# A change to a kernel

A Trainium2 kernel in Tile. Each change is traced through the code before it is run; then its result is given, and at the end why.

## The inputs

From the reference program:

~~~python
D_MODEL = 2048
BATCH = 1
SEQ = 512
DEPTH = 1
D_SSM = D_MODEL // 2
D_ATT = D_MODEL - D_SSM
SSM_HEADDIM = 64
SSM_HEADS = D_SSM // SSM_HEADDIM
SSM_GROUPS = 2
SSM_HPG = SSM_HEADS // SSM_GROUPS
SSM_STATE = 128
CONV_WIDTH = 4
CHUNK = 128
D_CONV = D_SSM + 2 * SSM_GROUPS * SSM_STATE
ATT_HEADDIM = 64
ATT_HEADS = D_ATT // ATT_HEADDIM
ATT_KV_HEADS = 2
ATT_QPK = ATT_HEADS // ATT_KV_HEADS
WINDOW = 128
D_KV = ATT_KV_HEADS * ATT_HEADDIM
PEER_HEADS = 8
PEER_KEYS = 128
PEER_EXPERTS = PEER_KEYS * PEER_KEYS
PEER_TOPK = 16
PEER_QDIM = 256
PEER_HALF = PEER_QDIM // 2
PEER_TOKEN_BLOCK = 128
N_MOD = 6
ALPHA = (2.0 * DEPTH) ** 0.25
BETA = (8.0 * DEPTH) ** -0.25
EPS = 1e-5
SPLIT_IDX = (D_SSM,
             D_SSM + D_CONV,
             D_SSM + D_CONV + SSM_HEADS,
             D_SSM + D_CONV + SSM_HEADS + D_ATT,
             D_SSM + D_CONV + SSM_HEADS + D_ATT + D_KV)
D_IN = SPLIT_IDX[-1] + D_KV
kernel_name = "hybrid_ssd_swa_peer_deepnorm_adaln"
~~~

## The kernel

This version passes the check below. Parts that the changes do not touch are left out, as marked.

~~~python
import math
from contextlib import ExitStack
import numpy as np
import concourse.bass as bass
import concourse.tile as tile
from concourse import mybir
from concourse.masks import make_identity
F32 = mybir.dt.float32
F32R = mybir.dt.float32r
BF16 = mybir.dt.bfloat16
I32 = mybir.dt.int32
U32 = mybir.dt.uint32
AF = mybir.ActivationFunctionType
ALU = mybir.AluOpType
AX = mybir.AxisListType
PSUM = bass.MemoryType.PSUM
P = 128
S = 512
D = 2048
NK = D // P
NB = S // P
H = 16
ALPHA = 2.0 ** 0.25
EPS = 1e-5
NEG = -1.0e30
LOW = -3.0e38
GB = 1
T0 = GB * P
ND = NB - GB
NT = S - T0
U0 = 9
U1 = 112
C_C = 0
C_BADA = 16
C_CW = C_BADA + 64
C_CB = C_CW + 48
C_D = C_CB + 12
C_GS = C_D + 8
C_GA = C_GS + 8
C_L1G = C_GA + 8
C_L1B = C_L1G + 16
NCOL = C_L1B + 16
def make_plan():
    plan = [[] for _ in range(P)]
    def spread(kind, b, steps, t0, t1):
        done = 0
        for i in range(t0, t1):
            want = -(-steps * (i + 1 - t0) // (t1 - t0))
            plan[i].append((kind, b, want - done))
            done = want
# ... lines 51 to 60 left out
class Tags:
    def __init__(self, pool, default=2, **bufs):
        self.pool, self.default, self.bufs, self.alias = pool, default, bufs, {}
    def tile(self, shape, dt, name, tag):
        tag = self.alias.get(tag, tag)
        return self.pool.tile(shape, dt, name=name, tag=tag, bufs=self.bufs.get(tag, self.default))
def body(ctx, tc, I, out, dbg=None):
    nc = tc.nc
    V, A, G, T = nc.vector, nc.scalar, nc.gpsimd, nc.tensor
    def dump(name, ap):
        if dbg is not None and name in dbg:
            nc.sync.dma_start(dbg[name], ap)
    const = ctx.enter_context(tc.tile_pool(name="const", bufs=1))
    hp = ctx.enter_context(tc.tile_pool(name="hp", bufs=1))
    cols = const.tile([P, NCOL], F32, name="cols")
    nc.sync.dma_start(cols, I["cols"])
    smallr = const.tile([P, 48], F32, name="smallr")
    nc.scalar.dma_start(smallr, I["small"].to_broadcast([P, 48]))
    ident = const.tile([P, P], F32, name="ident")
    make_identity(nc, ident)
    ones = const.tile([P, P], F32, name="ones")
    G.memset(ones, 1.0)
    triu = const.tile([P, P], F32, name="triu")
    G.affine_select(triu, ones, pattern=[[1, P]], compare_op=ALU.is_ge, fill=0.0, base=0, channel_multiplier=-1)
    iota = const.tile([P, P], F32, name="iota")
    G.iota(iota, pattern=[[1, P]], base=0, channel_multiplier=0, allow_small_or_imprecise_dtypes=True)
    iotab = const.tile([P, P], BF16, name="iotab")
    V.tensor_copy(iotab, iota)
    shift1 = const.tile([P, 16], F32, name="shift1")
    scale1 = const.tile([P, 16], F32, name="scale1")
    shift2 = const.tile([P, 16], F32, name="shift2")
    scale2 = const.tile([P, 16], F32, name="scale2")
    cs = const.tile([P, 16], F32, name="cs")
# ... lines 94 to 99 left out
    ct_ = const.tile([P, 16], F32, name="ct_")
    ch = const.tile([P, 16], F32, name="ch")
    V.tensor_scalar(ch, cols[:, C_C:C_C + 16], 0.5, None, ALU.mult)
    A.activation(ct_, ch, AF.Tanh)
    V.scalar_tensor_tensor(cs, ct_, 1.0, ch, ALU.add, ALU.mult)
    def split(st, raw, shape, tag, gain=None):
        hi = st.tile(shape, F32R, name="hi", tag=tag + "hi")
        lo = st.tile(shape, F32R, name="lo", tag=tag + "lo")
        return hi, lo, split_into(hi, lo, raw, gain)
    def split_into(hi, lo, raw, gain=None):
        if gain is None:
            A.copy(hi, raw)
            return V.tensor_tensor(lo, raw, hi.bitcast(F32), ALU.subtract)
        else:
            A.activation(hi, raw, AF.Copy, scale=gain)
            return V.scalar_tensor_tensor(lo, raw, gain, hi.bitcast(F32), ALU.mult, ALU.subtract)
    def mm3(ps, lh, ll, rh, rl, start, stop):
        T.matmul(ps, lh, rh, start=start, stop=False)
        T.matmul(ps, lh, rl, start=False, stop=False)
        T.matmul(ps, ll, rh, start=False, stop=stop)
    def rsq(pool, v, n, scale, tag):
        b = pool.tile([P, n], F32, name="rb", tag=tag + "b")
        t = pool.tile([P, n], F32, name="rt", tag=tag + "t")
        w = pool.tile([P, n], F32, name="rw", tag=tag + "w")
        V.tensor_scalar(b, v, scale, EPS, ALU.mult, ALU.add)
        A.sqrt(w, b)
        V.reciprocal(t, w)
        V.tensor_tensor(w, t, t, ALU.mult)
        V.tensor_tensor(w, w, b, ALU.mult)
        V.tensor_scalar(w, w, -0.5, 1.5, ALU.mult, ALU.add)
        V.tensor_tensor(t, t, w, ALU.mult)
        return t
    def ada(st, ps, ac, m, slot, dst, plus=None, pieces=((0, 1024), (1024, 1024))):
        for c0, w in pieces:
            n = 1024 // w
            acc = ac.tile([P, w], F32, name="acc", tag="ada")
            for k0 in range(0, 16, n):
                raw = st.tile([P, n, w], F32, name="wa", tag="raw" if (w == 512 and k0 // n % 2) else "rawa")
                nc.sync.dma_start(raw, I["w_ada"][k0 * P:(k0 + n) * P, m * D + c0:m * D + c0 + w].rearrange(
                    "(k p) c -> p k c", p=P))
                for kt in range(k0, k0 + n):
                    if kt == 0:
                        V.tensor_scalar(acc, raw[:, 0, :], cs[:, 0:1], None, ALU.mult)
                    else:
                        V.scalar_tensor_tensor(acc, raw[:, kt - k0, :], cs[:, kt:kt + 1], acc, ALU.mult, ALU.add)
                yield
            if plus is not None:
                pc = ps.tile([P, 512], F32, name="pc", tag="pc")
                for j in range(w // P):
                    T.matmul(pc[:, j:j + 1], acc[:, j * P:(j + 1) * P], ones[:, 0:1], start=True, stop=True)
                d0, dn = c0 // P, w // P
                V.scalar_tensor_tensor(dst[:, d0:d0 + dn], pc[:, :dn], plus,
                                       cols[:, C_BADA + slot * 16 + d0:C_BADA + slot * 16 + d0 + dn], ALU.add, ALU.add)
                continue
            for j in range(w // 512):
                osl = slice(c0 + j * 512, c0 + (j + 1) * 512)
                row = ac.tile([1, 512], F32, name="grow", tag="pre")
                nc.scalar.dma_start(row, I["bg"][slot:slot + 1, osl])
                pc = ps.tile([P, 512], F32, name="pc", tag="pc")
                T.matmul(pc[0:1, :], ones[:, 0:1], acc[:, j * 512:(j + 1) * 512], start=True, stop=True)
                V.tensor_tensor(row, pc[0:1, :], row, ALU.add)
                nc.scalar.dma_start(dst[:, osl], row)
    def run(gen):
        for _ in gen:
            pass
    def pump(gen, n):
        for _ in range(n):
            if next(gen, gen) is gen:
                return
    with ExitStack() as sa:
        st = sa.enter_context(tc.tile_pool(name="stA", bufs=2))
        mx = sa.enter_context(tc.tile_pool(name="mx", bufs=1))
        rt = Tags(sa.enter_context(tc.tile_pool(name="rt", bufs=2)), bT=1, cT=1, xdt=1, btok=1, cbm=1, hst=1, sc=1, sq=1, ada=1)
        ps = Tags(sa.enter_context(tc.tile_pool(name="psA", bufs=2, space=PSUM)), acc=3, m=4, pc=1)
        sst = Tags(st, raw=2, rawa=2)
        win = I["w_in"]
        hhi = hp.tile([P, NK, S], F32R, name="hhi", tag="ahi")
        hlo = hp.tile([P, NK, S], F32R, name="hlo", tag="alo")
        def ada1(q):
            piece = ((q * 512, 512),)
            yield from ada(sst, ps, rt, 1, 1, scale1, 1.0, piece)
            yield from ada(sst, ps, rt, 0, 0, shift1, 0.0, piece)
        def modulate(q):
            for k in range(q * 4, q * 4 + 4):
                xr = rt.tile([P, S], F32, name="xr", tag="t0")
                nc.scalar.dma_start(xr, I["xT"][:, k, :])
                V.tensor_scalar(xr, xr, scale1[:, k:k + 1], shift1[:, k:k + 1], ALU.mult, ALU.add)
                split_into(hhi[:, k, :], hlo[:, k, :], xr)
        def partgemm(src, ps_tile, k0, n):
            raw = sst.tile([P, n, P], F32, name="wi", tag="raw")
            nc.sync.dma_start(raw, src[:, k0:k0 + n, :])
            hi, lo, ins = split(sst, raw, [P, n, P], "w")
            for k in range(n):
                kk = k0 + k
                mm3(ps_tile, hi[:, k, :], lo[:, k, :], hhi[:, kk, :], hlo[:, kk, :], kk == 0, kk == NK - 1)
        def modrest():
            yield from ada(sst, ps, rt, 2, 0, g1s)
            yield from ada(sst, ps, rt, 3, 2, shift2, 0.0)
            yield from ada(sst, ps, rt, 4, 3, scale2, 1.0)
        rest = modrest()
        def colgemm(src, ps_tile, rate):
            for half in range(2):
                partgemm(src, ps_tile, half * 8, 8)
                pump(rest, rate)
        yssd = mx.tile([P, 8, S], F32, name="yssd")
        hcw = mx.tile([P, 60], F32, name="hcw")
        V.tensor_scalar(hcw, cols[:, C_CW:C_CW + 60], 0.5, None, ALU.mult)
        def conv_silu(ci, pst, dst):
            pre = rt.tile([P, S + 3], F32, name="pre", tag="pre")
            G.memset(pre[:, 0:3], 0.0)
            A.copy(pre[:, 3:], pst)
            u = rt.tile([P, S], F32, name="cu", tag="t0")
            V.tensor_scalar(u, pre[:, 0:S], hcw[:, ci * 4:ci * 4 + 1], hcw[:, 48 + ci:49 + ci], ALU.mult, ALU.add)
            for w in range(1, 4):
                V.scalar_tensor_tensor(u, pre[:, w:w + S], hcw[:, ci * 4 + w:ci * 4 + w + 1], u, ALU.mult, ALU.add)
            th = rt.tile([P, S], F32, name="th", tag="t1")
            A.activation(th, u, AF.Tanh)
            V.scalar_tensor_tensor(dst, th, 1.0, u, ALU.add, ALU.mult)
        gt_ = {}
        def group_tiles(g):
            gt_["bT"] = rt.tile([P, S], F32, name="bT", tag="bT")
            gt_["cT"] = rt.tile([P, S], F32, name="cT", tag="cT")
            return [gt_["bT"], gt_["cT"]] + [yssd[:, g * 4 + j, :] for j in range(4)]
        dsts = group_tiles(0)
        kT = mx.tile([P, P + S], F32, name="kT")
        G.memset(kT[:, :P], 0.0)
        run(ada1(0))
        modulate(0)
        wave = [ps.tile([P, 512], F32, name=f"pw{i}", tag="acc" if i < 3 else "m") for i in range(7)]
        for q in range(4):
            ahead = ada1(q + 1) if q < 3 else None
            for i in range(7):
                partgemm(win[i if i < 6 else 12], wave[i], q * 4, 4)
                if q < 3:
                    pump(ahead, 3)
                elif i < 6:
                    conv_silu(i, wave[i], dsts[i])
                else:
                    A.copy(kT[:, P:], wave[i])
            if q < 3:
                run(ahead)
                modulate(q + 1)
        vtok = mx.tile([P, NB, P], F32, name="vtok")
        dt = mx.tile([P, NB, H], F32, name="dt")
        pv = [ps.tile([P, 512], F32, name=f"pv{b}", tag="m") for b in range(NB)]
        for qd in range(4):
            raw = sst.tile([P, 4, 256], F32, name="wv", tag="raw")
            nc.sync.dma_start(raw, I["w_vdt"][:, qd * 4:qd * 4 + 4, :])
            hi, lo, ins = split(sst, raw, [P, 4, 256], "w")
            for b in range(NB):
                for k in range(4):
                    kk = qd * 4 + k
                    sl = slice(b * P, (b + 1) * P)
                    mm3(pv[b][:, :256], hhi[:, kk, sl], hlo[:, kk, sl], hi[:, k, :], lo[:, k, :], kk == 0, kk == NK - 1)
        for b in range(NB):
            A.copy(vtok[:, b, :], pv[b][:, :P])
            V.tensor_tensor(dt[:, b, :], pv[b][:, P:P + H], smallr[:, 0:H], ALU.add)
        sp = [mx.tile([P, NB, H], F32, name=f"sp{i}") for i in range(4)]
        V.tensor_scalar(sp[0], dt, -1.0, None, ALU.mult)
        V.tensor_tensor(sp[0], sp[0], dt, ALU.min)
        A.activation(sp[0], sp[0], AF.Exp)
        V.tensor_scalar(sp[1], sp[0], 2.0, None, ALU.add)
        V.reciprocal(sp[1], sp[1])
        V.tensor_tensor(sp[0], sp[0], sp[1], ALU.mult)
        V.tensor_tensor(sp[1], sp[0], sp[0], ALU.mult)
        V.tensor_scalar(sp[2], sp[1], 2.0 / 17, 2.0 / 15, ALU.mult, ALU.add)
        for n in (13, 11, 9, 7, 5, 3, 1):
            V.tensor_tensor(sp[2], sp[2], sp[1], ALU.mult)
            V.tensor_scalar(sp[2], sp[2], 2.0 / n, None, ALU.add)
        V.tensor_tensor(sp[2], sp[2], sp[0], ALU.mult)
        V.scalar_tensor_tensor(dt, dt, 0.0, sp[2], ALU.max, ALU.add)
        dump("dt", dt)
        an = mx.tile([P, H], F32, name="an")
        A.activation(an, smallr[:, H:2 * H], AF.Exp)
        da = mx.tile([P, NB, H], F32, name="da")
        V.scalar_tensor_tensor(da, dt, -1.0, an[:, None, :].to_broadcast([P, NB, H]), ALU.mult, ALU.mult)
        acol = mx.tile([P, NB, H], F32, name="acol")
        dte = mx.tile([P, NB, H], F32, name="dte")
        cd = mx.tile([P, NB, H], F32, name="cd")
        daf = da.rearrange("p c h -> p (c h)")
        pc = ps.tile([P, 512], F32, name="pc", tag="m")
        T.matmul(pc[:, 0:64], triu, daf, start=True, stop=True)
        T.matmul(pc[:, 64:128], ones, daf, start=True, stop=True)
        V.tensor_copy(acol.rearrange("p c h -> p (c h)"), pc[:, 0:64])
        V.tensor_copy(cd.rearrange("p c h -> p (c h)"), pc[:, 64:128])
        V.tensor_tensor(dte, cd, acol, ALU.subtract)
        A.activation(dte, dte, AF.Exp)
        A.activation(cd, cd, AF.Exp)
        pr = ps.tile([P, 512], F32, name="pr", tag="m")
        for b in range(NB):
            T.matmul(pr[:H, b * P:(b + 1) * P], da[:, b, :], triu, start=True, stop=True)
        asplit = mx.tile([P, S], F32R, name="asplit")
        pick = mx.tile([P, H], F32R, name="pick")
        V.tensor_tensor(pick, ident[:, 0:H], ident[:, 32:32 + H], ALU.add)
        V.tensor_copy(asplit[:48, :], ident[:48, 64:65].to_broadcast([48, S]))
        A.copy(asplit[:H, :], pr[:H, :])
        V.tensor_tensor(asplit[32:32 + H, :], pr[:H, :], asplit[:H, :].bitcast(F32), ALU.subtract)
        for g in range(2):
            xdt = rt.tile([P, NB, S], F32, name="xdt", tag="xdt")
            btok = rt.tile([P, NB, P], F32, name="btok", tag="btok")
            cbm = rt.tile([P, NB, P], F32, name="cbm", tag="cbm")
            hst = rt.tile([P, 3, S], F32, name="hst", tag="hst")
# ... lines 302 to 304 left out
            for i, dst in enumerate(dsts):
                if g == 1:
                    pa = ps.tile([P, 512], F32, name="pa", tag="acc")
                    colgemm(win[6 + i], pa, 3)
                    conv_silu(6 + i, pa, dst)
                if i == 0:
                    continue
                src = bT if i == 1 else dst
                pt = ps.tile([P, 512], F32, name="pt", tag="m")
                for b in range(NB):
                    T.transpose(pt[:, b * P:(b + 1) * P], src[:, b * P:(b + 1) * P], ident)
                if i == 1:
                    V.tensor_copy(btok.rearrange("p c n -> p (c n)"), pt)
                    pcb = ps.tile([P, 512], F32, name="pcb", tag="m")
                    for b in range(NB):
                        sl = slice(b * P, (b + 1) * P)
                        T.matmul(pcb[:, sl], bT[:, sl], cT[:, sl], start=True, stop=True)
                    V.tensor_tensor(cbm, pcb.rearrange("p (c l) -> p c l", l=P),
                                    triu[:, None, :].to_broadcast([P, NB, P]), ALU.mult)
                else:
                    hh = g * 8 + (i - 2) * 2
                    V.tensor_tensor(
                        xdt[:, :, (i - 2) * P:(i - 1) * P].rearrange("p c (r q) -> p c r q", q=64),
                        pt.rearrange("p (c r q) -> p c r q", r=2, q=64),
                        dt[:, :, hh:hh + 2].unsqueeze(3).to_broadcast([P, NB, 2, 64]), ALU.mult)
            for b in range(NB - 1):
                xd = rt.tile([P, S], F32, name="xd", tag="t0")
                V.tensor_tensor(xd.rearrange("p (r q) -> p r q", q=64), xdt[:, b, :].rearrange("p (r q) -> p r q", q=64),
                                dte[:, b, g * 8:g * 8 + 8].unsqueeze(2).to_broadcast([P, 8, 64]), ALU.mult)
                pst = ps.tile([P, 512], F32, name="pst", tag="m")
                T.matmul(pst, btok[:, b, :], xd, start=True, stop=True)
                if b == 0:
                    V.tensor_copy(hst[:, 0, :], pst)
                else:
                    hm = rt.tile([P, S], F32, name="hm", tag="t1")
                    V.tensor_tensor(hm.rearrange("p (r q) -> p r q", q=64),
                                    hst[:, b - 1, :].rearrange("p (r q) -> p r q", q=64),
                                    cd[:, b, g * 8:g * 8 + 8].unsqueeze(2).to_broadcast([P, 8, 64]), ALU.mult)
                    V.tensor_tensor(hst[:, b, :], pst, hm, ALU.add)
            for j in range(4):
                py = ps.tile([P, 512], F32, name="py", tag="m")
                for r in range(2):
                    h = g * 8 + j * 2 + r
                    pa = ps.tile([P, 512], F32, name="par", tag="m")
                    T.matmul(pa, pick[:48, h:h + 1].to_broadcast([48, P]), asplit[:48, :], start=True, stop=True)
                    e = rt.tile([P, S], F32, name="e", tag="e")
                    for b in range(NB):
                        sl = slice(b * P, (b + 1) * P)
                        V.tensor_scalar(e[:, sl], pa[:, sl], acol[:, b, h:h + 1], 0.0, ALU.subtract, ALU.min)
                    A.activation(e, e, AF.Exp)
                    ct = rt.tile([P, 3 * P], F32, name="ct", tag="ct")
                    A.activation(ct, pa[:, P:], AF.Exp)
                    V.tensor_tensor(e, e, cbm.rearrange("p c l -> p (c l)"), ALU.mult)
                    V.tensor_tensor(ct, ct, cT[:, P:], ALU.mult)
                    hs = slice((j * 2 + r) * 64, (j * 2 + r + 1) * 64)
                    for b in range(NB):
                        sl = slice(b * P, (b + 1) * P)
                        T.matmul(py[r * 64:(r + 1) * 64, sl], xdt[:, b, hs], e[:, sl], start=True, stop=b == 0)
                        if b > 0:
                            T.matmul(py[r * 64:(r + 1) * 64, sl], hst[:, b - 1, hs], ct[:, (b - 1) * P:b * P], start=False, stop=True)
                yv = yssd[:, g * 4 + j, :]
                V.scalar_tensor_tensor(yv, yv, cols[:, C_D + g * 4 + j:C_D + g * 4 + j + 1], py, ALU.mult, ALU.add)
        dump("yssd0", yssd)
        yatt = mx.tile([P, 8, S], F32, name="yatt")
        mask = mx.tile([P, 2, 256], F32, name="mask")
        mk1 = mask[:, 1, :]
        G.memset(mk1, 0.0)
        G.affine_select(mk1, mk1, pattern=[[-1, 256]], compare_op=ALU.is_ge, fill=NEG, base=P, channel_multiplier=1)
        G.affine_select(mk1, mk1, pattern=[[1, 256]], compare_op=ALU.is_ge, fill=NEG, base=-1, channel_multiplier=-1)
        G.affine_select(mask[:, 0, :], mk1, pattern=[[1, 256]], compare_op=ALU.is_ge, fill=NEG, base=-P, channel_multiplier=0)
        rsum = mx.tile([P, 8], F32, name="rsum")
        G.memset(rsum, 0.0)
        def square_sum(c, y):
            sq = rt.tile([P, S], F32, name="sq", tag="sq")
            A.activation(sq, y, AF.Square)
            pc = ps.tile([P, 512], F32, name="pq", tag="pc")
            for b in range(NB):
                T.matmul(pc[:, b:b + 1], sq[:, b * P:(b + 1) * P], ones[:, 0:1], start=True, stop=True)
            V.tensor_tensor(rsum[:, c:c + NB], rsum[:, c:c + NB], pc[:, 0:NB], ALU.add)
        for i in range(8):
            pa = ps.tile([P, 512], F32, name="pa", tag="acc")
            colgemm(win[13 + i], pa, 3)
            q = rt.tile([P, S], F32, name="q", tag="t1")
            A.copy(q, pa)
            sc = rt.tile([P, NB, 2, 256], F32, name="sc", tag="xdt" if i % 2 else "sc")
            for b0 in (0, 2):
                pS = [ps.tile([P, 512], F32, name=f"pS{r}", tag="m") for r in range(2)]
                for b in (b0, b0 + 1):
                    for r in range(2):
                        rs = slice(r * 64, (r + 1) * 64)
                        T.matmul(pS[r][:, (b - b0) * 256:(b - b0 + 1) * 256], q[rs, b * P:(b + 1) * P],
                                 kT[rs, b * P:b * P + 256], start=True, stop=True)
                mk = mask if b0 == 0 else mask[:, 1:2, :].to_broadcast([P, 2, 256])
                for r in range(2):
                    V.scalar_tensor_tensor(sc[:, b0:b0 + 2, r, :], pS[r].rearrange("p (b k) -> p b k", b=2), 0.125,
                                           mk, ALU.mult, ALU.add)
            mm = rt.tile([P, NB, 2], F32, name="mm", tag="mm")
            V.tensor_reduce(mm, sc, AX.X, ALU.max)
            snk = smallr[:, 2 * H + 2 * i:2 * H + 2 * i + 2][:, None, :].to_broadcast([P, NB, 2])
            V.tensor_tensor(mm, mm, snk, ALU.max)
            es = rt.tile([P, NB, 2], F32, name="es", tag="es")
            V.tensor_tensor(es, snk, mm, ALU.subtract)
            A.activation(es, es, AF.Exp)
            V.tensor_scalar(mm, mm, -1.0, None, ALU.mult)
            sm = rt.tile([P, NB, 2], F32, name="sm", tag="sm")
            for b in range(NB):
                for r in range(2):
                    A.activation(sc[:, b, r, :], sc[:, b, r, :], AF.Exp, bias=mm[:, b, r:r + 1],
                                 accum_out=sm[:, b, r:r + 1])
            V.tensor_tensor(sm, sm, es, ALU.add)
            V.reciprocal(sm, sm)
            po = ps.tile([P, 512], F32, name="po", tag="m")
            for b in range(NB):
                pp = ps.tile([P, 512], F32, name="pp", tag="m")
                for r in range(2):
                    V.tensor_scalar(sc[:, b, r, :], sc[:, b, r, :], sm[:, b, r:r + 1], None, ALU.mult)
                    for kb in range(2):
                        if b == 0 and kb == 0:
                            continue
                        T.transpose(pp[:, (r * 2 + kb) * P:(r * 2 + kb + 1) * P], sc[:, b, r, kb * P:(kb + 1) * P], ident)
                pT = rt.tile([P, 4, P], F32, name="pT", tag="e")
                if b == 0:
                    A.copy(pT[:, 1, :], pp[:, P:2 * P])
                    A.copy(pT[:, 3, :], pp[:, 3 * P:4 * P])
                else:
                    A.copy(pT.rearrange("p a l -> p (a l)"), pp)
                for r in range(2):
                    od = po[r * 64:(r + 1) * 64, b * P:(b + 1) * P]
                    vs = slice(r * 64, (r + 1) * 64)
                    if b > 0:
                        T.matmul(od, vtok[:, b - 1, vs], pT[:, r * 2, :], start=True, stop=False)
                    T.matmul(od, vtok[:, b, vs], pT[:, r * 2 + 1, :], start=b == 0, stop=True)
            V.tensor_copy(yatt[:, i, :], po)
            square_sum(4, yatt[:, i, :])
        dump("yatt", yatt)
        for i in range(8):
            pa = ps.tile([P, 512], F32, name="pa", tag="acc")
            colgemm(win[21 + i], pa, 3)
            zh = rt.tile([P, S], F32, name="zh", tag="t0")
            th = rt.tile([P, S], F32, name="zt", tag="t1")
            A.activation(zh, pa, AF.Copy, scale=0.5)
            A.activation(th, pa, AF.Tanh, scale=0.5)
            V.scalar_tensor_tensor(th, th, 1.0, zh, ALU.add, ALU.mult)
            V.tensor_tensor(yssd[:, i, :], yssd[:, i, :], th, ALU.mult)
            square_sum(0, yssd[:, i, :])
        run(rest)
        dump("yssd", yssd)
        rms = const.tile([P, 8], F32, name="rms")
        V.tensor_copy(rms, rsq(rt, rsum, 8, 1.0 / 1024, "q"))
        mhi = hp.tile([P, NK, S], F32R, name="mhi", tag="ahi")
        mlo = hp.tile([P, NK, S], F32R, name="mlo", tag="alo")
        for i in range(8):
            split_into(mhi[:, 8 + i, :], mlo[:, 8 + i, :], yatt[:, i, :], cols[:, C_GA + i:C_GA + i + 1])
        for i in range(8):
            split_into(mhi[:, i, :], mlo[:, i, :], yssd[:, i, :], cols[:, C_GS + i:C_GS + i + 1])
    st = Tags(ctx.enter_context(tc.tile_pool(name="st", bufs=2)), raw=3, whi=3, wlo=3)
    keep = ctx.enter_context(tc.tile_pool(name="keep", bufs=1))
    st.alias = {"rawa": "raw"}
    h2t = keep.tile([P, D], F32, name="h2t")
    gacc = keep.tile([P, D], F32, name="gacc")
    exi = keep.tile([P, P], I32, name="exi")
    adot = keep.tile([P, P], F32, name="adot")
    gw0 = keep.tile([P, P], F32, name="gw0")
    with ExitStack() as sb:
        xb = sb.enter_context(tc.tile_pool(name="xb", bufs=1))
        rt = Tags(sb.enter_context(tc.tile_pool(name="rtB", bufs=2)), t1=5)
        ps = Tags(sb.enter_context(tc.tile_pool(name="psB", bufs=2, space=PSUM)), acc=6, m=2)
        g1 = xb.tile([P, D], F32, name="g1")
        nc.scalar.dma_start(g1, g1s[0:1, :].to_broadcast([P, D]))
        xres = xb.tile([P, NB, D], F32, name="xres")
        for b in range(NB):
            nc.scalar.dma_start(xres[:, b, :], I["x"][b * P:(b + 1) * P, :])
        stats = xb.tile([P, NB, 4, 6], F32, name="stats")
        mv = xb.tile([P, NB, 2], F32, name="mv")
        gc = xb.tile([P, 16], F32, name="gc")
        bc = xb.tile([P, 16], F32, name="bc")
        V.tensor_tensor(gc, cols[:, C_L1G:C_L1G + 16], scale2, ALU.mult)
        V.tensor_tensor(bc, cols[:, C_L1B:C_L1B + 16], scale2, ALU.mult)
        V.tensor_tensor(bc, bc, shift2, ALU.add)
        h2hi, h2lo = mhi, mlo
        def norm1(b):
            V.bn_aggr(mv[:, b, :], stats[:, b, :, :])
            rs = rsq(rt, mv[:, b, 1:2], 1, 1.0, "l")
            sl = slice(b * P, (b + 1) * P)
            for q in range(4):
                xq = xres[:, b, q * 512:(q + 1) * 512]
                V.tensor_scalar(xq, xq, mv[:, b, 0:1], rs[:, 0:1], ALU.subtract, ALU.mult)
                pt = ps.tile([P, 512], F32, name="pt", tag="m")
                for k in range(4):
                    T.transpose(pt[:, k * P:(k + 1) * P], xres[:, b, (q * 4 + k) * P:(q * 4 + k + 1) * P], ident)
                hT = rt.tile([P, 4, P], F32, name="hT", tag="hT")
                for k in range(4):
                    kk = q * 4 + k
                    if k < 3:
                        A.activation(hT[:, k, :], pt[:, k * P:(k + 1) * P], AF.Identity,
                                     scale=gc[:, kk:kk + 1], bias=bc[:, kk:kk + 1])
                    else:
                        V.tensor_scalar(hT[:, k, :], pt[:, k * P:(k + 1) * P], gc[:, kk:kk + 1], bc[:, kk:kk + 1],
                                        ALU.mult, ALU.add)
                hi, lo = h2hi[:, q * 4:q * 4 + 4, sl], h2lo[:, q * 4:q * 4 + 4, sl]
                A.copy(hi, hT)
                G.tensor_tensor(lo, hT, hi.bitcast(F32), ALU.subtract)
                if b < GB:
                    pb = ps.tile([P, 512], F32, name="pb", tag="m")
                    for k in range(4):
                        T.transpose(pb[:, k * P:(k + 1) * P], hT[:, k, :], ident)
                    A.copy(h2t[:, q * 512:(q + 1) * 512], pb)
            nc.scalar.dma_start(xns[b], xres[:, b, :])
        for tbs, dc in [(t, d) for t in ((0, 1), (2, 3)) for d in range(4)]:
            dsl = slice(dc * 512, (dc + 1) * 512)
            t1 = {}
            for half in (1, 0):
                pa = {b: ps.tile([P, 512], F32, name=f"po{b}", tag="acc") for b in tbs}
                for q in range(2):
                    raw = st.tile([P, 4, 512], F32, name="wo", tag="raw")
                    nc.sync.dma_start(raw, I["w_out"][dc, half * 2 + q])
                    hl = [split(st, raw[:, 2 * n:2 * n + 2, :], [P, 2, 512], "w") for n in range(2)]
                    for b in tbs:
                        sl = slice(b * P, (b + 1) * P)
                        for k in range(4):
                            kk = half * 8 + q * 4 + k
                            hi, lo = hl[k // 2][:2]
                            mm3(pa[b], mhi[:, kk, sl], mlo[:, kk, sl], hi[:, k % 2, :], lo[:, k % 2, :],
                                q == 0 and k == 0, q == 1 and k == 3)
                for b in tbs:
                    if half == 1:
                        t1[b] = rt.tile([P, 512], F32, name="t1", tag="t1")
# ... lines 532 to 539 left out
    yg = Tags(ctx.enter_context(tc.tile_pool(name="yg", bufs=1)), row=3, gl=2)
    pending, count = [], [0]
    def consume(after):
        n, row = pending.pop(0)
# ... lines 544 to 554 left out
    def fetch(pace, after, lag):
# ... lines 556 to 563 left out
        row = yg.tile([P, D], F32, name="row", tag="row")
        G.tensor_copy(row[:, 0:1], pace)
        G.indirect_dma_start(out=row, out_offset=None, in_=I["u" if n < P else "v"],
                             in_offset=bass.IndirectOffsetOnAxis(ap=exi[:, n % P:n % P + 1], axis=0))
        pending.append((n, row))
    ps = Tags(ctx.enter_context(tc.tile_pool(name="psC", bufs=2, space=PSUM)), acc=6, m=2)
    ps.alias = {"pc": "m"}
    with ExitStack() as sc_:
        sel = sc_.enter_context(tc.tile_pool(name="sel", bufs=1))
        rt = Tags(sc_.enter_context(tc.tile_pool(name="rtC", bufs=2)), best=1, pos=1, gsm=1, pf=1, gq=1, oj=4,
                  qT=3, gb=1, tr0=1, tr1=1, tr2=1, gf0=1, gf1=1, gf2=1)
        rt.alias = {"ada": "gq", "pre": "qT", "oi": "qT", "keyT": "oj", "o1": "oj", "pu": "oj"}
        vals = sel.tile([P, NB, 16, 16], F32, name="vals")
        idx = sel.tile([P, NB, 16, 16], F32, name="idx")
        gate2 = ada(st, ps, rt, 5, 1, g2s)
        def colgemm2(src, ps_tile, c0):
            raw = st.tile([P, 16, P], F32, name="wu", tag="raw")
            nc.sync.dma_start(raw, src)
            for half in range(2):
                hi, lo, ins = split(st, raw[:, half * 8:half * 8 + 8, :], [P, 8, P], "w")
                for k in range(8):
                    kk = half * 8 + k
                    mm3(ps_tile, hi[:, k, :], lo[:, k, :], h2hi[:, kk, c0:], h2lo[:, kk, c0:], kk == 0, kk == NK - 1)
            return hi, lo, ins
        def top16(dv, di, src, n):
            s2 = rt.tile([P, 256], F32, name="s2", tag="s2")
            V.max(dv[:, 0:8], src)
            V.max_index(di[:, 0:8], dv[:, 0:8], src)
            V.match_replace(out=s2[:, :n], in_to_replace=dv[:, 0:8], in_values=src, imm_value=LOW)
            V.max(dv[:, 8:16], s2[:, :n])
            V.max_index(di[:, 8:16], dv[:, 8:16], s2[:, :n])
        lrow = []
        for n in range(2):
            r = yg.tile([P, D], F32, name="lrow", tag="row")
            nc.scalar.dma_start(r, I["rows"][n:n + 1, :].to_broadcast([P, D]))
            lrow.append(r)
        for b in range(NB):
            xr = yg.tile([P, D], F32, name="xr", tag="row")
# ... lines 602 to 605 left out
        for hc in range(16):
            pa = ps.tile([P, 512], F32, name="pa", tag="acc")
            colgemm2(I["w_q"][hc], pa, 0)
            pump(gate2, 2)
            keyT = rt.tile([P, P], F32, name="keyT", tag="keyT")
            nc.scalar.dma_start(keyT, I["keysT"][:, hc, :])
            qT = rt.tile([P, S], F32, name="qT", tag="qT")
            A.copy(qT, pa)
            pS = ps.tile([P, 512], F32, name="pS", tag="m")
            iu = rt.tile([P, NB, 16], U32, name="iu", tag="iu")
# ... lines 616 to 623 left out
        gw = sel.tile([P, NB, P], F32, name="gw")
        isel = sel.tile([P, NB, P], F32, name="isel")
        jsel = sel.tile([P, NB, P], F32, name="jsel")
        def second_topk(b):
            vv = vals[:, b, :, :].rearrange("p (h c) k -> p h c k", c=2)
            ii = idx[:, b, :, :].rearrange("p (h c) k -> p h c k", c=2)
            best = rt.tile([P, 8, 16], F32, name="best", tag="best")
            pos = rt.tile([P, 8, 16], U32, name="pos", tag="pos")
            for h in range(8):
                cand = rt.tile([P, 16, 16], F32, name="cand", tag="cand")
# ... lines 634 to 637 left out
            pu = rt.tile([P, 8, 16], U32, name="pu", tag="pu")
            pf = rt.tile([P, 8, 16], F32, name="pf", tag="pf")
            for which, (dst, op, arg) in enumerate(((isel, ALU.logical_shift_right, 4), (jsel, ALU.bitwise_and, 15))):
                V.tensor_scalar(pu, pos, arg, None, op)
                V.tensor_copy(pf, pu)
                for h in range(8):
                    eq = rt.tile([P, 16, 16], F32, name="eq", tag="cand")
# ... lines 645 to 655 left out
            sm = rt.tile([P, 8], F32, name="gsm", tag="gsm")
# ... lines 657 to 660 left out
        def build_g(b):
            tr = []
            for n, src in enumerate((isel, jsel, gw)):
                pt = ps.tile([P, 512], F32, name="ptg", tag="m")
                T.transpose(pt[:, :P], src[:, b, :], ident)
                t = rt.tile([P, P], F32, name=f"tr{n}", tag=f"tr{n}")
# ... lines 667 to 670 left out
            for n in range(3):
                gb = rt.tile([P, P], BF16, name="gb", tag="gb")
                gf = rt.tile([P, P], F32, name=f"gf{n}", tag=f"gf{n}")
# ... lines 674 to 679 left out
            def onehots(k):
                tsl = slice(k * 2, k * 2 + 2)
                oj = rt.tile([P, 2, P], BF16, name="oj", tag="oj")
                for tt in range(2):
                    G.tensor_scalar(oj[:, tt, :], iotab, jT[:, k * 2 + tt:k * 2 + tt + 1], None, ALU.is_equal)
                o1 = rt.tile([P, 2, P], BF16, name="o1", tag="o1")
                V.tensor_tensor(o1, iotab[:, None, :].to_broadcast([P, 2, P]),
                                iT[:, tsl].unsqueeze(2).to_broadcast([P, 2, P]), ALU.is_equal)
                oi = rt.tile([P, 2, 3, P], BF16, name="oi", tag="oi")
# ... lines 689 to 692 left out
            def gather(k, oj, oi, pg):
                for tt in range(2):
                    for n in range(3):
                        T.matmul(pg[:, (k % 2 * 2 + tt) * P:(k % 2 * 2 + tt + 1) * P], oj[:, tt, :], oi[:, tt, n, :],
                                 start=n == 0, stop=n == 2)
            def keep_g(k, pg):
                t4 = k // 2
                if t4 % 8 == 0:
                    gq[0] = rt.tile([P, P, 32], F32, name="gq", tag="gq")
                A.copy(gq[0][:, :, t4 % 8 * 4:t4 % 8 * 4 + 4], pg.rearrange("p (t i) -> p i t", t=4))
                if t4 % 8 == 7:
                    nc.scalar.dma_start(gds[(b - GB) * 4 + t4 // 8].rearrange("g j i t -> j g (i t)"),
                                        gq[0].rearrange("p (g i) t -> p g (i t)", i=4))
            hot, pgs = {}, {}
            for k in range(64 + 2):
                if k < 64:
                    hot[k] = onehots(k)
                if 0 <= k - 1 < 64:
                    if (k - 1) % 2 == 0:
                        pg = ps.tile([P, 512], F32, name="pg", tag="m")
# ... lines 713 to 717 left out
        def dense_u(i):
            pa = ps.tile([P, 512], F32, name="pa", tag="acc")
            hl = colgemm2(I["uT"][i], pa[:, :NT], T0)
            gl = yg.tile([P, NT], F32, name="gl", tag="gl")
            A.activation(gl, pa[:, :NT], AF.Gelu)
            nc.scalar.dma_start(gas[i], gl)
            return hl
# ... lines 725 to 736 left out
    with ExitStack() as sv:
        rt = Tags(sv.enter_context(tc.tile_pool(name="rtD", bufs=2)))
        wv = sv.enter_context(tc.tile_pool(name="wv", bufs=1))
        wp3 = wv.tile([P, 2, 4, NT], F32R, name="wp3")
        fst = wv.tile([P, NB, 4, 6], F32, name="fst")
        fmv = wv.tile([P, NB, 2], F32, name="fmv")
        slots = [wp3]
        def weights(gi):
            w = rt.tile([P, 4, NT], F32, name="w", tag="w")
            nc.scalar.dma_start(w, gas[gi * 4:gi * 4 + 4].rearrange("i j t -> j i t"))
            gt = rt.tile([P, NT // 32, 4, 32], F32, name="gt", tag="gt")
            nc.scalar.dma_start(gt.rearrange("p q i t -> p q (i t)"), gds[:, gi].rearrange("q j i t -> j q (i t)"))
            wr = w.rearrange("p i (q t) -> p q i t", t=32)
            for i in range(4):
                V.tensor_tensor(wr[:, :, i, :], wr[:, :, i, :], gt[:, :, i, :], ALU.mult)
            wp = slots[gi % 3]
            split_into(wp[:, 0], wp[:, 1], w)
            return wp
        def finish(b, y):
            V.bn_aggr(fmv[:, b, :], fst[:, b, :, :])
            q = rsq(rt, fmv[:, b, 1:2], 1, 1.0, "f")
            for hf in range(4):
                sl = slice(hf * 512, (hf + 1) * 512)
                V.scalar_tensor_tensor(y[:, sl], y[:, sl], fmv[:, b, 0:1], l2g[:, sl], ALU.subtract, ALU.mult)
                V.scalar_tensor_tensor(y[:, sl], y[:, sl], q[:, 0:1], l2b[:, sl], ALU.mult, ALU.add)
                eng = nc.sync if hf % 2 else nc.scalar
                eng.dma_start(out[b * P:(b + 1) * P, sl], y[:, sl])
        def big(src):
            r = yg.tile([P, D], F32, name="big", tag="row")
            nc.scalar.dma_start(r, src)
            return r
# ... lines 768 to 774 left out
        yacc = hp.tile([P, NB, D], F32, name="yacc", tag="ahi")
        l2g = yacc[:, ND, :]
        wpr = hp.tile([P, 2, 2, 4, NT], F32R, name="wpr", tag="alo")
# ... lines 778 to 781 left out
        for sg in range(16):
            last = sg == 15
            for dc in range(4):
                dsl = slice(dc * 512, (dc + 1) * 512)
                pa = [ps.tile([P, 512], F32, name=f"pv{b}", tag="acc") for b in range(ND)]
                for part in range(2):
                    gi = sg * 2 + part
                    raw = st.tile([P, 4, 512], F32, name="wvv", tag="raw")
# ... lines 790 to 803 left out
                for b in range(ND):
# ... lines 805 to 808 left out
                    if last:
                        t = rt.tile([P, 512], F32, name="tl", tag="lrow")
# ... lines 811 to 817 left out
                    if sg == 14:
                        r = rt.tile([P, 512], F32, name="rs", tag="lrow")
# ... lines 820 to 837 left out
    cs = np.ascontiguousarray
# ... lines 839 to 847 left out
    wi = np.concatenate([xbc[:, xo], k, q[:, perm], z], axis=1)
    wi = wi.reshape(NK, P, 29, P).transpose(2, 1, 0, 3)
# ... lines 850 to 852 left out
    cols = np.concatenate([
        colv(f("c")[0]), colv(ba[0]), colv(ba[1]), colv(ba[3]), colv(ba[4]), cw, colv(f("conv_b")[0][xo]),
        colv(np.repeat(f("d_skip")[0], 64)), colv(f("ssm_norm_g")[0]), colv(f("attn_norm_g")[0][perm]),
        colv(f("ln1_g")[0]), colv(f("ln1_b")[0])], axis=1)
# ... lines 857 to 881 left out
def kernel(**inputs):
# ... lines 883 to 886 left out
    aps = {n: nc.dram_tensor(n, t.shape, mybir.dt.from_np(t.dtype), kind="ExternalInput").ap()
           for n, t in arrays.items()}
    out = nc.dram_tensor("out", (S, D), F32, kind="ExternalOutput").ap()
# ... lines 890 to 895 left out
~~~

## The check

Each version is built for the chip and then run in the instruction-level simulator with its race detector on. The run must end, and the outputs must be finite and agree with the reference within bounds. A version can fail by a data race, a semaphore race, a deadlock, NaN or inf, wrong values, a read of memory that it has not written, or a refusal by the build. The simulator fills memory that was never written with NaN and refuses most reads of bytes that still belong to an earlier tile. Tile gives a tile its slot at its first write; tiles of one tag take their slots in the order in which the code first writes them, while other ready work may be reordered; a deadlock over slots is found when the kernel is built.

## Change 1, to the kernel above

~~~diff
--- before.py
+++ after.py
@@ -170,23 +170,46 @@
         st = sa.enter_context(tc.tile_pool(name="stA", bufs=2))
         mx = sa.enter_context(tc.tile_pool(name="mx", bufs=1))
         rt = Tags(sa.enter_context(tc.tile_pool(name="rt", bufs=2)), bT=1, cT=1, xdt=1, btok=1, cbm=1, hst=1, sc=1, sq=1, ada=1)
-        ps = Tags(sa.enter_context(tc.tile_pool(name="psA", bufs=2, space=PSUM)), acc=3, m=4, pc=1)
+        ps = Tags(sa.enter_context(tc.tile_pool(name="psA", bufs=2, space=PSUM)), acc=2, m=4, pc=1, pq=1)
         sst = Tags(st, raw=2, rawa=2)
         win = I["w_in"]
         hhi = hp.tile([P, NK, S], F32R, name="hhi", tag="ahi")
         hlo = hp.tile([P, NK, S], F32R, name="hlo", tag="alo")
+        turn = [0]
+        def early(m, slot, dst, plus, q):
+            acc = rt.tile([P, 512], F32, name="acc", tag="ada")
+            pc = ps.tile([P, 512], F32, name="pc", tag="pc")
+            for k0 in range(0, NK, 4):
+                pool, tag = ((rt, "xdt"), (rt, "sc"), (mx, "ya0"), (mx, "ya1"))[turn[0] % 4]
+                turn[0] += 1
+                raw = pool.tile([P, 4, 512], F32, name="wa", tag=tag)
+                nc.sync.dma_start(raw, I["w_ada"][k0 * P:(k0 + 4) * P, m * D + q * 512:m * D + (q + 1) * 512].rearrange(
+                    "(k p) c -> p k c", p=P))
+                for k in range(3):
+                    if k0 + k == 0:
+                        V.tensor_scalar(acc, raw[:, 0, :], cs[:, 0:1], None, ALU.mult)
+                    else:
+                        V.scalar_tensor_tensor(acc, raw[:, k, :], cs[:, k0 + k:k0 + k + 1], acc, ALU.mult, ALU.add)
+                T.matmul(pc[0:1, :], cs[:, k0 + 3:k0 + 4], raw[:, 3, :], start=k0 == 0, stop=k0 + 4 == NK)
+                yield
+            row = rt.tile([1, 512], F32, name="erow", tag="pre")
+            A.copy(row, pc[0:1, :])
+            for j in range(4):
+                T.matmul(pc[:, j:j + 1], acc[:, j * P:(j + 1) * P], ones[:, 0:1], start=True, stop=False)
+                T.matmul(pc[:, j:j + 1], row[:, j * P:(j + 1) * P], ones[0:1, 0:1], start=False, stop=True)
+            V.scalar_tensor_tensor(dst[:, q * 4:q * 4 + 4], pc[:, :4], plus,
+                                   cols[:, C_BADA + slot * 16 + q * 4:C_BADA + slot * 16 + q * 4 + 4], ALU.add, ALU.add)
         def ada1(q):
-            piece = ((q * 512, 512),)
-            yield from ada(sst, ps, rt, 1, 1, scale1, 1.0, piece)
-            yield from ada(sst, ps, rt, 0, 0, shift1, 0.0, piece)
+            yield from early(1, 1, scale1, 1.0, q)
+            yield from early(0, 0, shift1, 0.0, q)
         def modulate(q):
             for k in range(q * 4, q * 4 + 4):
                 xr = rt.tile([P, S], F32, name="xr", tag="t0")
                 nc.scalar.dma_start(xr, I["xT"][:, k, :])
-                V.tensor_scalar(xr, xr, scale1[:, k:k + 1], shift1[:, k:k + 1], ALU.mult, ALU.add)
+                A.activation(xr, xr, AF.Identity, scale=scale1[:, k:k + 1], bias=shift1[:, k:k + 1])
                 split_into(hhi[:, k, :], hlo[:, k, :], xr)
-        def partgemm(src, ps_tile, k0, n):
-            raw = sst.tile([P, n, P], F32, name="wi", tag="raw")
+        def partgemm(src, ps_tile, k0, n, tag="raw"):
+            raw = sst.tile([P, n, P], F32, name="wi", tag=tag)
             nc.sync.dma_start(raw, src[:, k0:k0 + n, :])
             hi, lo, ins = split(sst, raw, [P, n, P], "w")
             for k in range(n):
@@ -209,8 +232,8 @@
             G.memset(pre[:, 0:3], 0.0)
             A.copy(pre[:, 3:], pst)
             u = rt.tile([P, S], F32, name="cu", tag="t0")
-            V.tensor_scalar(u, pre[:, 0:S], hcw[:, ci * 4:ci * 4 + 1], hcw[:, 48 + ci:49 + ci], ALU.mult, ALU.add)
-            for w in range(1, 4):
+            A.activation(u, pst, AF.Identity, scale=hcw[:, ci * 4 + 3:ci * 4 + 4], bias=hcw[:, 48 + ci:49 + ci])
+            for w in range(3):
                 V.scalar_tensor_tensor(u, pre[:, w:w + S], hcw[:, ci * 4 + w:ci * 4 + w + 1], u, ALU.mult, ALU.add)
             th = rt.tile([P, S], F32, name="th", tag="t1")
             A.activation(th, u, AF.Tanh)
@@ -225,13 +248,13 @@
         G.memset(kT[:, :P], 0.0)
         run(ada1(0))
         modulate(0)
-        wave = [ps.tile([P, 512], F32, name=f"pw{i}", tag="acc" if i < 3 else "m") for i in range(7)]
+        wave = [ps.tile([P, 512], F32, name=f"pw{i}", tag=("acc", "acc", "m", "m", "m", "m", "pq")[i]) for i in range(7)]
         for q in range(4):
             ahead = ada1(q + 1) if q < 3 else None
             for i in range(7):
-                partgemm(win[i if i < 6 else 12], wave[i], q * 4, 4)
+                partgemm(win[i if i < 6 else 12], wave[i], q * 4, 4, ("raw", "rawa")[i % 2])
                 if q < 3:
-                    pump(ahead, 3)
+                    pump(ahead, 1)
                 elif i < 6:
                     conv_silu(i, wave[i], dsts[i])
                 else:
@@ -283,6 +306,8 @@
         V.tensor_copy(acol.rearrange("p c h -> p (c h)"), pc[:, 0:64])
         V.tensor_copy(cd.rearrange("p c h -> p (c h)"), pc[:, 64:128])
         V.tensor_tensor(dte, cd, acol, ALU.subtract)
+        nacol = mx.tile([P, NB, H], F32, name="nacol")
+        V.tensor_scalar(nacol, acol, -1.0, None, ALU.mult)
         A.activation(dte, dte, AF.Exp)
         A.activation(cd, cd, AF.Exp)
         pr = ps.tile([P, 512], F32, name="pr", tag="m")
@@ -350,11 +375,10 @@
                     e = rt.tile([P, S], F32, name="e", tag="e")
                     for b in range(NB):
                         sl = slice(b * P, (b + 1) * P)
-                        V.tensor_scalar(e[:, sl], pa[:, sl], acol[:, b, h:h + 1], 0.0, ALU.subtract, ALU.min)
-                    A.activation(e, e, AF.Exp)
+                        A.activation(e[:, sl], pa[:, sl], AF.Exp, bias=nacol[:, b, h:h + 1])
                     ct = rt.tile([P, 3 * P], F32, name="ct", tag="ct")
                     A.activation(ct, pa[:, P:], AF.Exp)
-                    V.tensor_tensor(e, e, cbm.rearrange("p c l -> p (c l)"), ALU.mult)
+                    V.scalar_tensor_tensor(e, e, 1.0, cbm.rearrange("p c l -> p (c l)"), ALU.min, ALU.mult)
                     V.tensor_tensor(ct, ct, cT[:, P:], ALU.mult)
                     hs = slice((j * 2 + r) * 64, (j * 2 + r + 1) * 64)
                     for b in range(NB):
@@ -365,22 +389,21 @@
                 yv = yssd[:, g * 4 + j, :]
                 V.scalar_tensor_tensor(yv, yv, cols[:, C_D + g * 4 + j:C_D + g * 4 + j + 1], py, ALU.mult, ALU.add)
         dump("yssd0", yssd)
-        yatt = mx.tile([P, 8, S], F32, name="yatt")
+        ya = [mx.tile([P, 4, S], F32, name=f"ya{i}", tag=f"ya{i}") for i in range(2)]
+        yatt = [ya[i // 4][:, i % 4, :] for i in range(8)]
         mask = mx.tile([P, 2, 256], F32, name="mask")
         mk1 = mask[:, 1, :]
         G.memset(mk1, 0.0)
         G.affine_select(mk1, mk1, pattern=[[-1, 256]], compare_op=ALU.is_ge, fill=NEG, base=P, channel_multiplier=1)
         G.affine_select(mk1, mk1, pattern=[[1, 256]], compare_op=ALU.is_ge, fill=NEG, base=-1, channel_multiplier=-1)
         G.affine_select(mask[:, 0, :], mk1, pattern=[[1, 256]], compare_op=ALU.is_ge, fill=NEG, base=-P, channel_multiplier=0)
-        rsum = mx.tile([P, 8], F32, name="rsum")
-        G.memset(rsum, 0.0)
-        def square_sum(c, y):
+        rsum = ps.tile([P, 512], F32, name="rsum", tag="pq")
+        V.memset(rsum[:, 0:8], 0.0)
+        def square_sum(c, y, last):
             sq = rt.tile([P, S], F32, name="sq", tag="sq")
             A.activation(sq, y, AF.Square)
-            pc = ps.tile([P, 512], F32, name="pq", tag="pc")
             for b in range(NB):
-                T.matmul(pc[:, b:b + 1], sq[:, b * P:(b + 1) * P], ones[:, 0:1], start=True, stop=True)
-            V.tensor_tensor(rsum[:, c:c + NB], rsum[:, c:c + NB], pc[:, 0:NB], ALU.add)
+                T.matmul(rsum[:, c + b:c + b + 1], sq[:, b * P:(b + 1) * P], ones[:, 0:1], start=False, stop=last)
         for i in range(8):
             pa = ps.tile([P, 512], F32, name="pa", tag="acc")
             colgemm(win[13 + i], pa, 3)
@@ -434,9 +457,8 @@
                     if b > 0:
                         T.matmul(od, vtok[:, b - 1, vs], pT[:, r * 2, :], start=True, stop=False)
                     T.matmul(od, vtok[:, b, vs], pT[:, r * 2 + 1, :], start=b == 0, stop=True)
-            V.tensor_copy(yatt[:, i, :], po)
-            square_sum(4, yatt[:, i, :])
-        dump("yatt", yatt)
+            V.tensor_copy(yatt[i], po)
+            square_sum(4, yatt[i], i == 7)
         for i in range(8):
             pa = ps.tile([P, 512], F32, name="pa", tag="acc")
             colgemm(win[21 + i], pa, 3)
@@ -446,15 +468,15 @@
             A.activation(th, pa, AF.Tanh, scale=0.5)
             V.scalar_tensor_tensor(th, th, 1.0, zh, ALU.add, ALU.mult)
             V.tensor_tensor(yssd[:, i, :], yssd[:, i, :], th, ALU.mult)
-            square_sum(0, yssd[:, i, :])
+            square_sum(0, yssd[:, i, :], i == 7)
         run(rest)
         dump("yssd", yssd)
         rms = const.tile([P, 8], F32, name="rms")
-        V.tensor_copy(rms, rsq(rt, rsum, 8, 1.0 / 1024, "q"))
+        V.tensor_copy(rms, rsq(rt, rsum[:, 0:8], 8, 1.0 / 1024, "q"))
         mhi = hp.tile([P, NK, S], F32R, name="mhi", tag="ahi")
         mlo = hp.tile([P, NK, S], F32R, name="mlo", tag="alo")
         for i in range(8):
-            split_into(mhi[:, 8 + i, :], mlo[:, 8 + i, :], yatt[:, i, :], cols[:, C_GA + i:C_GA + i + 1])
+            split_into(mhi[:, 8 + i, :], mlo[:, 8 + i, :], yatt[i], cols[:, C_GA + i:C_GA + i + 1])
         for i in range(8):
             split_into(mhi[:, i, :], mlo[:, i, :], yssd[:, i, :], cols[:, C_GS + i:C_GS + i + 1])
     st = Tags(ctx.enter_context(tc.tile_pool(name="st", bufs=2)), raw=3, whi=3, wlo=3)
~~~

### Trace

1. The hunks in order.
   - PSUM pool `psA`: `acc` goes from 3 to 2 and tag `pq=1` is new.
   - `early` replaces `ada` for `scale1`/`shift1`. It touches `rt` tags `ada`, `xdt`, `sc`, `pre`, `mx` tags `ya0`/`ya1`, and PSUM `pc`.
   - `modulate` moves its affine to the Scalar engine, and `partgemm` gains a tag.
   - `conv_silu` takes tap 3 from `pst` on the Scalar engine; the loop becomes `range(3)`.
   - `wave` is spread over `acc`, `m`, `pq`. The tags alternate `raw`/`rawa`, and the pump rate falls to 1.
   - `nacol` is new. `e` becomes exp first, with the min afterwards.
   - `yatt` becomes two [P,4,S] tiles in a list.
   - `rsum` moves to PSUM tag `pq` and is accumulated by matmuls with `start=False`.

2. PSUM count: `acc=2, m=4, pc=1, pq=1` is 8 banks of 8, and the earlier total was 3+4+1 = 8. `wave` takes acc, acc, m, m, m, m, pq, so 7 tiles on 7 slots. The eighth bank, `pc`, is used by `early`. During the wave nothing else asks for `acc` or `m`: `rest` is first pumped in `colgemm`, which runs at g == 1. Then `pv` needs four `m` slots, which free when `conv_silu(2..5)` have read their tiles. `wave[6]` frees after `A.copy(kT[:, P:], wave[i])`. No cycle is found.

3. `early`, first trips. For q=0, m=1: k0=0 puts `raw` in `xdt`, k0=4 in `sc`, k0=8 in `ya0`, k0=12 in `ya1`. Each is [P,4,512] F32, 8192 bytes. `xdt` is [P,4,512], `sc` is [P,4,2,256], `ya0` is [P,4,512], also 8192 bytes each, so no slot grows. `turn` returns to 0 modulo 4 after each call. The next `xdt` write waits for the three V reads and the one matmul of the previous `raw`. Those readers come earlier in the code and need only their own DMA, `cs`, `acc` and `pc`.

   Do the weights cover all k? V takes k0+0, +1, +2 and the matmul takes k0+3 (3, 7, 11, 15). All 16 blocks are used once. `acc` is written by `tensor_scalar` at k0=0, k=0 before any accumulation.

4. The `pc` bits in `early`. The row group writes `pc[0:1, :]` with start at k0=0 and stop at k0=12, four matmuls at M=1, N=512. `A.copy(row, pc[0:1, :])` reads it. Column matmuls then write `pc[:, j:j+1]`, which overlap the row in partition 0. Could column 0 overwrite the row before the copy? Tile orders the write after the read of the same tile.

   For each j the first matmul has start=True. The Trainium skill's PSUM page says this clears the bits of the whole bank in the written quadrants but leaves data. The second, start=False, finds column j's bit just set and adds. j=1's clear drops the bit of column 0, which is already complete. The pairs are not interleaved, so no partial sum is lost.

   Operands: `row[:, jP:(j+1)P]` is [1,128] and `ones[0:1, 0:1]` is [1,1], giving [128,1], the row transposed onto partitions. Value: the sum over partitions of `acc` plus the row term, plus `plus`, plus bias at column `slot*16 + q*4 + j`. That is the formula of `ada` with d0 = q*4.

5. Generator length. `ada1` yields 4+4 = 8 times. `pump(ahead, 1)` over seven i gives 7, and `run(ahead)` finishes before `modulate(q + 1)`. At the fifth `next` the first `early` finalises, releasing `pc` and `ada` before the second claims them. For q=3 `ahead` is None, and the `q < 3` test guards it. `erow` in `pre` (2 slots) is [1,512], smaller than [P,515].

6. `modulate`: Identity with [P,1] scale and bias, in place on `xr`; `norm1` uses the same form. ACTIVATE is func(scale*in + bias), matching mult then add. `scale1` already includes the 1.0, and both tables are written for columns q*4..q*4+3 before `modulate(q)`.

7. `partgemm` tag: `rawa` receives [P,4,P], 2 KiB. The remaining `ada` users here have w=1024, n=1, so 4 KiB, and `raw` still holds 4 KiB tiles (`wi` with n=8, `wv`). No slot grows.

8. `conv_silu`: `pre[:, 3:]` equals `pst`, so the old w=3 term `pre[:, 3:3+S]*hcw[ci*4+3]` equals the new first line without its bias. Taps 0, 1, 2 follow. `pre[:, 0:3]` is still zeroed, and `pre[:, 3:]` is still written before V reads it. The sum is only reordered.

9. Decay. Old: exp(min(pa − acol, 0)) * cbm. New: exp(pa + nacol), then min 1.0, times `cbm`. Since exp is monotone, min(exp x, 1) = exp(min(x, 0)). `nacol` is written by V from `acol` before the g loop, and the bias is [P,1].

   Could exp overflow where l < s? x is then positive, up to the decay summed across a chunk of 128; above about 88 the result is inf in `e`. `ALU.min` with 1.0 then gives 1, and `cbm` is 0 there by `triu`, so the product is 0 and no inf times 0 arises. The sizes of `dt` and `an` come from host inputs that are left out. If the check rejected an infinite intermediate this could matter; the stated rule asks for finite outputs, and the value is clipped before any other use. This remains a residual doubt.

10. `yatt` list: i=0..3 in `ya0`, 4..7 in `ya1`. `V.tensor_copy(yatt[i], po)`, the Square and `split_into` all take [P,512]. The `wa` tiles in those tags were consumed before the attention phase. The first `ya0` write is at i=0, the first `ya1` at i=4, and every slice is written before its split. The old index form survives in no printed line.

11. `rsum` in PSUM. The slot's previous tile is `wave[6]`, whose reader `A.copy(kT...)` precedes. `V.memset(rsum[:, 0:8], 0.0)` writes fp32 PSUM from VectorE, which is legal; the former G memset would not have been. Matmuls go to columns 4..7 for eight i, then 0..3 for eight i, never with start.

    What are the written bits? `wave[6]` began with start=True at N=512, M=128 and set all columns. The matmuls therefore add to 0. Had they been clear, the first would overwrite a zero: the same result. The PSUM page names this memset-to-0, no-`first_mm` idiom as valid on trn2.

    Does any start=True hit this bank while it is live? `pq` has a single slot of its own, and the `pc`, `m` and `acc` tiles occupy other banks. Stop is set at i == 7 for both column sets, before `rsq` reads.

12. `rsq(rt, rsum[:, 0:8], ...)`: one PSUM input in `V.tensor_scalar` to an SBUF `b`; the later operations use only SBUF. All 8 columns are written. The column meaning (0..3 ssd, 4..7 attention) is unchanged.

13. Space: `nacol` adds 4*16*4 = 256 bytes, while the 32-byte `rsum` leaves SBUF and `yatt` 16 KiB becomes 8+8 KiB. Growth is tiny; the full total cannot be formed from the printed lines.

14. Weighing: no certain fault was found. The riskiest new access is the `start=False` accumulation into `rsum`, closed by `V.memset(rsum[:, 0:8], 0.0)` on a bank of its own. Next is a possible infinite `e`, closed by `ALU.min` with 1.0. The forecast is a pass, with E as the leading alternative.

Verdict before the run: it passes the check (chance of passing: 83 in 100).

### Result

The version produced NaN or inf.

~~~text
NonfiniteError: dt.float32@par_2197_set+128:[[512, 128], [1, 128]]_acted has 25 nonfinite elements, 0.152587890625%
~~~

## Trying a fix

Step 9's residual doubt is the fault: `par_2197_set+128` is `pa[:, sl]` at b=1, and 25 nonfinite of 128 × 128 elements is 0.152587890625%. The Exp itself is refused, before `ALU.min`; its argument must be clamped first, which Relu can do on the Scalar engine.

~~~diff
--- before.py
+++ after.py
@@ -307,6 +307,4 @@
         V.tensor_copy(cd.rearrange("p c h -> p (c h)"), pc[:, 64:128])
         V.tensor_tensor(dte, cd, acol, ALU.subtract)
-        nacol = mx.tile([P, NB, H], F32, name="nacol")
-        V.tensor_scalar(nacol, acol, -1.0, None, ALU.mult)
         A.activation(dte, dte, AF.Exp)
         A.activation(cd, cd, AF.Exp)
@@ -376,8 +374,9 @@
                     for b in range(NB):
                         sl = slice(b * P, (b + 1) * P)
-                        A.activation(e[:, sl], pa[:, sl], AF.Exp, bias=nacol[:, b, h:h + 1])
+                        A.activation(e[:, sl], pa[:, sl], AF.Relu, scale=-1.0, bias=acol[:, b, h:h + 1])
+                    A.activation(e, e, AF.Exp, scale=-1.0)
                     ct = rt.tile([P, 3 * P], F32, name="ct", tag="ct")
                     A.activation(ct, pa[:, P:], AF.Exp)
-                    V.scalar_tensor_tensor(e, e, 1.0, cbm.rearrange("p c l -> p (c l)"), ALU.min, ALU.mult)
+                    V.tensor_tensor(e, e, cbm.rearrange("p c l -> p (c l)"), ALU.mult)
                     V.tensor_tensor(ct, ct, cT[:, P:], ALU.mult)
                     hs = slice((j * 2 + r) * 64, (j * 2 + r + 1) * 64)
~~~

Relu of `acol - pa` is never negative, so Exp with scale -1.0 stays between 0 and 1 and equals the old exp(min(pa - acol, 0)). The subtraction remains on the Scalar engine and no tile is added; `nacol` goes. The new risks are the support for Relu with a column bias, and a later fault that this one hid, chiefly in the `rsum` accumulation in PSUM. Both look small. Chance of passing: 86 in 100.

The patched version stopped with an error in the simulator.

~~~text
RuntimeError: I-2546: start=False matmul into rsum_2375 outside an open accumulation group in that PSUM bank (none started, already stopped, or the data belongs to another group): missing start=True?
~~~

### A second try, on top of the first

The first fault is no longer reported, and another that it hid now shows: the message names `rsum_2375` and a `start=False` matmul outside an open group. `rsum` takes tag `pq` after `wave[6]`, whose group stopped with its k=15 matmul. `V.memset(rsum[:, 0:8], 0.0)` opens no group, and `square_sum` passes `start=False` from its first matmul on. Step 11 argued from the written bits, where adding to zero is right, but the check demands an open group. `stop=last` would also stop columns 4..7 before columns 0..3 begin. A repair can open one group over all eight columns and close it after the last sum. A start per column would clear its neighbours' bits, so a zero product from `kT[:, :P]` opens and closes the group, keeping the PSUM accumulation.

~~~diff
--- before.py
+++ after.py
@@ -398,10 +398,10 @@
         G.affine_select(mask[:, 0, :], mk1, pattern=[[1, 256]], compare_op=ALU.is_ge, fill=NEG, base=-P, channel_multiplier=0)
         rsum = ps.tile([P, 512], F32, name="rsum", tag="pq")
-        V.memset(rsum[:, 0:8], 0.0)
-        def square_sum(c, y, last):
+        T.matmul(rsum[:, 0:8], kT[:, :P], ones[:, 0:8], start=True, stop=False)
+        def square_sum(c, y):
             sq = rt.tile([P, S], F32, name="sq", tag="sq")
             A.activation(sq, y, AF.Square)
             for b in range(NB):
-                T.matmul(rsum[:, c + b:c + b + 1], sq[:, b * P:(b + 1) * P], ones[:, 0:1], start=False, stop=last)
+                T.matmul(rsum[:, c + b:c + b + 1], sq[:, b * P:(b + 1) * P], ones[:, 0:1], start=False, stop=False)
         for i in range(8):
             pa = ps.tile([P, 512], F32, name="pa", tag="acc")
@@ -458,5 +458,5 @@
                     T.matmul(od, vtok[:, b, vs], pT[:, r * 2 + 1, :], start=b == 0, stop=True)
             V.tensor_copy(yatt[i], po)
-            square_sum(4, yatt[i], i == 7)
+            square_sum(4, yatt[i])
         for i in range(8):
             pa = ps.tile([P, 512], F32, name="pa", tag="acc")
@@ -468,5 +468,6 @@
             V.scalar_tensor_tensor(th, th, 1.0, zh, ALU.add, ALU.mult)
             V.tensor_tensor(yssd[:, i, :], yssd[:, i, :], th, ALU.mult)
-            square_sum(0, yssd[:, i, :], i == 7)
+            square_sum(0, yssd[:, i, :])
+        T.matmul(rsum[:, 0:8], kT[:, :P], ones[:, 0:8], start=False, stop=True)
         run(rest)
         dump("yssd", yssd)
~~~

`kT[:, :P]` is zeroed and never rewritten, so both added matmuls contribute 0. The opening one starts all eight columns on all 128 partitions, every sum adds inside that group, and the closing one overlaps each column before `rsq` reads it. No tile or bank is added. The risk is a stricter rule for narrower matmuls within a wider group, or a further fault in the value comparison; both seem less likely than a pass. Chance of passing: 83 in 100.

The patched version passed the check.

The run confirms both repairs by the check's rules; it was not run on a chip. Relu with Exp bounds the exponential, and the two zero products open and close one group over the eight `rsum` columns. Both faults are removed by the check's rules: the exponential's argument is bounded, and the sums now fall inside a group opened with `start=True`. On trn2 the zero seed would likely have given the same sums, so there the two zero products mainly satisfy the check. The Scalar-engine subtraction and the PSUM accumulation stay. The fused min and the `V.memset` of `rsum` are given up, for an added Scalar pass and two matmuls. No other printed place needs mending.

## Why change 1 failed

The first rule is the stated check, NaN or inf, which the first message shows applied to an instruction's own result and not only to outputs. Before the change, `ALU.subtract, ALU.min` with 0.0 stood ahead of exp and kept its argument at or below zero, also for the elements that `triu` masks later.

The second rule is the simulator's: a matmul with `start=False`, issued as these are, needs an open accumulation group in its PSUM bank. Zeros written by VectorE do not open one, and neither do written bits left by a group that has stopped. Before the change `square_sum` gave each product `start=True, stop=True` and added the results in SBUF, so every matmul opened its own group.

On a chip. The inf would, by the code's arithmetic, be clipped to 1 and multiplied by `cbm`'s zero there, so the outcome is likely harmless. The accumulation onto zeros with no `first_mm` is a form that the Trainium skill's PSUM page gives as valid on trn2, so the refused `rsum` matmuls would likely have summed correctly.

The trace in hindsight. Step 9 went wrong. It computed that "above about 88 the result is inf in `e`", then closed on the later clip, taking "the stated rule asks for finite outputs" to exempt intermediates. It was not established that the simulator looks only at outputs: "NaN or inf" stands in the check as a failure of its own. The input size was unprinted, so before the run overflow was possible rather than certain.

Step 11 went wrong too, in its conclusion. Its account of the bits and of the zero seed holds for trn2, but it took that as enough for the check. The second run refused the `start=False` matmul because no group was open. The step had itself noted that the matmuls go "never with start" and that `wave[6]` began the earlier group, whose last product had `stop=True`.

Step 14 named these two accesses as the riskiest, and closed each with the reason that failed: `V.memset` for the one, `ALU.min` for the other. The verdict stood at 83. The patched version passed only after both were mended.

To carry over. When a change moves a clamp from before an exponential to after it, bound the exponential's argument over the masked elements too, and treat an infinite intermediate as a failure under a check that counts inf on the way. When it accumulates with `start=False`, find the matmul that opens the group, and see that no stop closes it before the last addition: zeroed memory and set bits may satisfy the chip and still fail the check.
